# A change to a kernel

A Trainium2 kernel in raw Bass. Each change is traced through the code before it is run; then its result is given, and at the end why.

## The inputs

From the reference program:

~~~python
D_MODEL = 2048
BATCH = 1
SEQ = 512
DEPTH = 2
N_META = 16
N_MIXERS = 2
EPS = 1e-6
A_INNER = 2 * D_MODEL
A_HEADS = 8
A_HEAD_IN = A_INNER // A_HEADS
A_DV = A_HEAD_IN
A_DQK = A_HEAD_IN // 2
A_CONV = 4
A_CHUNK = 64
B_HEAD_DIM = 128
B_HEADS = D_MODEL // B_HEAD_DIM
B_INNER = B_HEADS * B_HEAD_DIM
B_QBLOCK = 128
N_A = (DEPTH + 1) // 2
N_B = DEPTH // 2
kernel_name = 'hybrid_mlstm_fox_meta'
_drawn_inputs = setup_inputs
def setup_inputs(seed: int = 0) -> dict:
    key = jax.random.key(seed)
    ks = jax.random.split(key, 24)
    nrm = jax.random.normal
    f32 = jnp.float32
    x = nrm(ks[0], (BATCH, SEQ, D_MODEL), f32)
    meta_tokens = nrm(ks[1], (N_META, D_MODEL), f32)
    a_norm = 1.0 + 0.02 * nrm(ks[2], (N_A, D_MODEL), f32)
    a_w_in = nrm(ks[3], (N_A, D_MODEL, 3 * A_INNER), f32) * D_MODEL ** -0.5
    a_conv_w = nrm(ks[4], (N_A, A_CONV, A_INNER), f32) * A_CONV ** -0.5
    a_conv_b = 0.02 * nrm(ks[5], (N_A, A_INNER), f32)
    a_w_q = nrm(ks[6], (N_A, A_HEADS, A_HEAD_IN, A_DQK), f32) * A_HEAD_IN ** -0.5
    a_w_k = nrm(ks[7], (N_A, A_HEADS, A_HEAD_IN, A_DQK), f32) * A_HEAD_IN ** -0.5
    a_w_v = nrm(ks[8], (N_A, A_HEADS, A_HEAD_IN, A_DV), f32) * A_HEAD_IN ** -0.5
    gate_in = 2 * A_HEADS * A_DQK + A_HEADS * A_DV
    a_w_gate = nrm(ks[9], (N_A, gate_in, 2 * A_HEADS), f32) * gate_in ** -0.5
    b_in = 0.1 * nrm(ks[10], (N_A, A_HEADS), f32)
    b_fg = jnp.linspace(3.0, 6.0, A_HEADS, dtype=f32)[None, :] + 0.1 * nrm(ks[11], (N_A, A_HEADS), f32)
    a_b_gate = jnp.concatenate([b_in, b_fg], axis=-1)
    a_head_norm = 1.0 + 0.02 * nrm(ks[12], (N_A, A_INNER), f32)
    a_skip = 1.0 + 0.02 * nrm(ks[13], (N_A, A_INNER), f32)
    a_w_out = nrm(ks[14], (N_A, A_INNER, D_MODEL), f32) * A_INNER ** -0.5
    b_norm = 1.0 + 0.02 * nrm(ks[15], (N_B, D_MODEL), f32)
    b_w_in = nrm(ks[16], (N_B, D_MODEL, 4 * B_INNER + B_HEADS), f32) * D_MODEL ** -0.5
    b_b_f = 3.0 + 0.5 * nrm(ks[17], (N_B, B_HEADS), f32)
    b_q_norm = 1.0 + 0.02 * nrm(ks[18], (N_B, B_HEAD_DIM), f32)
    b_k_norm = 1.0 + 0.02 * nrm(ks[19], (N_B, B_HEAD_DIM), f32)
    b_w_out = nrm(ks[20], (N_B, B_INNER, D_MODEL), f32) * B_INNER ** -0.5
    final_norm = 1.0 + 0.02 * nrm(ks[21], (D_MODEL,), f32)
    return {'x': x, 'meta_tokens': meta_tokens,
            'a_norm': a_norm, 'a_w_in': a_w_in, 'a_conv_w': a_conv_w, 'a_conv_b': a_conv_b,
            'a_w_q': a_w_q, 'a_w_k': a_w_k, 'a_w_v': a_w_v, 'a_w_gate': a_w_gate, 'a_b_gate': a_b_gate,
            'a_head_norm': a_head_norm, 'a_skip': a_skip, 'a_w_out': a_w_out,
            'b_norm': b_norm, 'b_w_in': b_w_in, 'b_b_f': b_b_f, 'b_q_norm': b_q_norm,
            'b_k_norm': b_k_norm, 'b_w_out': b_w_out, 'final_norm': final_norm}
def setup_inputs(seed=0):
    import zlib
    import numpy as np
    out = dict(_drawn_inputs(seed))
    spreads = {}
    factors = {'a_conv_b': 3.274,
     'a_head_norm': 5.773,
     'a_skip': 8.0,
     'b_norm': 8.0,
     'b_q_norm': 8.0,
     'b_k_norm': 8.0,
     'final_norm': 2.764}
    for name, (base, spread) in spreads.items():
        noise = np.random.default_rng([zlib.crc32(name.encode()), seed]).standard_normal(out[name].shape)
        drawn = base * np.exp(spread * noise) if base else spread * noise
        out[name] = __import__('jax').numpy.asarray(drawn.astype(out[name].dtype))
    for name, factor in factors.items():
        out[name] = (out[name] * factor).astype(out[name].dtype)
    return out
~~~

## The kernel

This version passes the check below. Parts that the changes do not touch are left out, as marked.

~~~python
from contextlib import ExitStack
import concourse.bass as bass
from concourse import mybir
F32 = mybir.dt.float32
F32R = mybir.dt.float32r
ALU = mybir.AluOpType
ACT = mybir.ActivationFunctionType
AX_X = mybir.AxisListType.X
ds = bass.ds
P = 128
BANK = 512
def hybrid_trunk(nc, x, meta_tokens, a_norm, a_w_in, a_conv_w, a_conv_b, a_w_q, a_w_k, a_w_v,
                 a_w_gate, a_b_gate, a_head_norm, a_skip, a_w_out, b_norm, b_w_in, b_b_f,
                 b_q_norm, b_k_norm, b_w_out, final_norm, out):
    _, SEQ, D = x.shape
    META = meta_tokens.shape[0]
    T = META + SEQ
    HT = T // 2
    HS = SEQ // 2
    KT = D // P
    AI = a_w_in.shape[2] // 3
    AH, DV, DQK = a_w_q.shape[1], a_w_q.shape[2], a_w_q.shape[3]
    CT = DV // P
    QT = DQK // P
    NG = a_w_gate.shape[2]
    BH, BD = b_b_f.shape[1], b_q_norm.shape[1]
    TAPS = a_conv_w.shape[1]
    EPS = 1e-6
    S_TILES = [(0, META)] + [(META + P * i, P) for i in range(SEQ // P)]
    NS = len(S_TILES)
    NT = SEQ // P
    E_OFF = [sum(T - s for s, _ in S_TILES[:j]) for j in range(NS + 1)]
# ... lines 33 to 35 left out
    A3_0 = A2_0 + AH * A2_PER
    B1_0 = A3_0 + 2 * KT
    B2_0 = B1_0 + 1 + BH * B1_PER
# ... lines 39 to 45 left out
    FT = AI // P
    C_CW, C_CB = 0, TAPS * FT
# ... lines 48 to 53 left out
    with ExitStack() as ctx:
        def sb(name, shape, dt=F32, scope=ctx):
            return scope.enter_context(nc.sbuf_tensor(name, shape, dt))
        def sem(name):
            return ctx.enter_context(nc.semaphore(name))
# ... lines 59 to 64 left out
        y_d = dram("y_scratch", [P, FT * T])
# ... lines 66 to 68 left out
        XH = sb("xh", [P, KT, T], F32R)
        XL = sb("xl", [P, KT, T], F32R)
# ... lines 71 to 74 left out
        ones = sb("ones", [P, P])
        causal01 = sb("causal01", [P, P])
        par = sb("par", [P, NPAR])
        rstd = sb("rstd", [P, T])
        rtmp = sb("rtmp", [P, T])
        eps_t = sb("eps", [P, 1])
        sq = [sb(f"sq{i}", [P, T]) for i in range(2)]
# ... lines 82 to 84 left out
        hT0 = sb("h0", [P, KT, T], scope=s0)
        x_nat = sb("x_nat", [P, NT, D], scope=s0)
        meta_nat = sb("meta_nat", [META, D], scope=s0)
# ... lines 88 to 101 left out
        wg = sb("wg", [P, 2 * QT + CT, NG], scope=s1)
        gacc = sb("gacc", [NG, T], scope=s1)
        bg = sb("bg", [NG, 1], scope=s1)
        s1.close()
# ... lines 106 to 116 stand in the diff
        th2 = [sb(f"th2{i}", [P, T], scope=s2) for i in range(2)]
        mix = sb("mix", [P, T], scope=s2)
        gate2 = sb("gate2", [P, T], scope=s2)
        yb = [sb(f"yb{i}", [P, T], scope=s2) for i in range(2)]
        aT = sb("aT", [P, NS, AH], scope=s2)
        s2.close()
        s2g = ExitStack()
        gr = {n: sb(f"gr_{n}", [AH, T], scope=s2g)
# ... lines 125 to 132 stand in the diff
        Y = sb("y", [P, BH, SEQ], scope=s4)
        QR = sb("q_raw", [P, SEQ], scope=s4)
# ... lines 135 to 146 left out
        th4 = sb("th4", [P, SEQ], scope=s4)
# ... lines 148 to 154 left out
        hT5 = sb("h5", [P, KT, T], scope=s5)
        o_nat = [sb(f"o_nat{i}", [P, BANK], scope=s5) for i in range(2)]
        s5.close()
        mm = [ctx.enter_context(nc.psum_tensor(f"mm{i}", [P, 2 * BANK], F32)) for i in range(2)]
        ax = [ctx.enter_context(nc.psum_tensor(f"ax{i}", [P, 2 * BANK], F32)) for i in range(2)]
        def halves(ps, n=HT, rows=P):
            return ps[0:rows, :].rearrange("p (a n) -> p a n", a=2)[:, :, 0:n]
# ... lines 162 to 167 stand in the diff
        (x_loaded, par_loaded, const_ready, ident0, par_tr, par_ready, x_tr, h_copied, h_stored, h_loaded,
         sq_ready, sumsq_done, ln_ready, rstd_ready, xt_ready, xh_ready, xl_ready) = (sem(n) for n in (
            "x_loaded", "par_loaded", "const_ready", "ident0", "par_tr", "par_ready", "x_tr", "h_copied",
# ... lines 171 to 186 left out
        y_stored = [sem(f"y_stored{i}") for i in range(2)]
        y_loaded, h_acc, h_stored2, h_loaded2 = (sem(n) for n in ("y_loaded", "h_acc", "h_stored2", "h_loaded2"))
# ... lines 189 to 200 left out
        w_q = a_w_q[0].rearrange("h (k p) m -> p (h k) m", p=P)
        w_k = a_w_k[0].rearrange("h (k p) m -> p (h k) m", p=P)
# ... lines 203 to 208 stand in the diff
        @block.sync
        def _(sp):
            def load(b, par_, src, cols=P, tiles=KT, at=0, done=None):
# ... lines 212 to 217 left out
            def load_qkv(h, par_):
                b = qkv_block(h)
                load(b, par_, w_k[:, ds(h * CT, CT), :], DQK, CT, DQK, wk_raw_ready)
                sp.wait_ge(wk_raw_ready, h * 16 + 16)
                load(b, par_, w_q[:, ds(h * CT, CT), :], DQK, CT)
                load(b + 1, 1 - par_, w_v[:, ds(h * CT, CT), :], DV, CT)
                if not (isinstance(h, int) and h == 0):
# ... lines 225 to 230 stand in the diff
            sp.wait_ge(h_stored, 16)
            with sp.Fori(1, AH) as h:
# ... lines 233 to 256 left out
        def _(pool):
# ... lines 258 to 303 left out
            def load_v_floor(h):
                src = v_d[ds(h, 1)].rearrange("a p n -> (a p) n")
# ... lines 306 to 318 left out
            with pool.Fori(0, AH - 1) as h:
                pool.wait_ge(e_arg, h * NS + NS)
                load_negm(h + 1)
                pool.wait_ge(sc_done, h * NS + NS)
                load_qk(h + 1)
                pool.wait_ge(pv_done, h * (1 + CT) + (1 + CT))
# ... lines 325 to 335 stand in the diff
            pool.wait_ge(h_acc, 2 * KT)
            pool.dma_start(h_d, flat(hT3[:, :, :])).then_inc(h_stored2, 16)
# ... lines 338 to 347 left out
        def _(act):
            def round_w(b, par_):
                if isinstance(b, int) and b >= BLOCKS:
                    return
                act.wait_ge(w_raw_ready[par_], b * 8 + (16 - 8 * par_))
                if not (isinstance(b, int) and b < 2):
                    act.wait_ge(blk_done, b - 1)
                act.activation(w_hi[par_][:, :], w_raw[par_][:, :], ACT.Copy).then_inc(w_hi_ready, 1)
            def inv_sqrt(src, dst, scale, tmp, n, view, ln, done):
                act.activation(view(tmp), src, ACT.Ln, bias=eps_t[:, 0:1], scale=scale).then_inc(ln, 1)
                act.wait_ge(ln, n)
                act.activation(dst, tmp, ACT.Exp, scale=-0.5).then_inc(done, 1)
# ... lines 360 to 363 left out
                    (b_q_norm[0], 1, 2, KT), (b_k_norm[0], 1, 2, KT + 1)]
            for src, n, t, at in rows:
# ... lines 366 to 380 stand in the diff
            act.wait_ge(sumsq_done, KT)
            inv_sqrt(halves(mm[1]), rstd[:, :], 1.0 / D, rtmp[:, :], 1, two, ln_ready, rstd_ready)
            for j in range(KT):
                act.wait_ge(xt_ready, j + 1)
                act.activation(XH[:, j, :], xt0[j % 2][:, :], ACT.Copy).then_inc(xh_ready, 1)
# ... lines 386 to 388 left out
            def conv_tile(h, c, n, npar):
# ... lines 390 to 392 left out
                src = halves(mm[p])
# ... lines 394 to 400 left out
                act.activation(two(conv[p][:, :]), src, ACT.Identity,
                               bias=par[:, ds(h * CT + (C_CB + c), 1)],
                               scale=par[:, ds(h * CT + (C_CW + (TAPS - 1) * FT + c), 1)]).then_inc(cv_aff, 1)
# ... lines 404 to 422 left out
            with act.Fori(1, AH) as h:
                b0 = xm_block(h, 0)
# ... lines 425 to 437 left out
            act.activation(gr["floor"][:, :], gr["m"][:, :], ACT.Exp, scale=-1.0).then_inc(gexp, 1)
# ... lines 439 to 449 stand in the diff
                        act.wait_ge(e_arg, h * NS + NS)
                        act.activation(EW[0:META, 0:T], EW[0:META, 0:T], ACT.Exp).then_inc(e_ready, 1)
                        act.activation(EW[:, T:], EW[:, T:], ACT.Exp).then_inc(e_ready, 1)
                for c in range(CT):
                    act.wait_ge(g_ready, h * (2 * CT) + (CT + c + 1))
                    if c >= 2:
                        act.wait_ge(sumg_done, h * CT + (c - 1))
                    act.activation(sq[c % 2][:, :], G[:, c, :], ACT.Square).then_inc(sqg_ready, 1)
                for c in range(CT):
                    k = CT + c
# ... lines 460 to 475 stand in the diff
            for f in range(2):
                act.wait_ge(y_loaded, 16 * (f + 1))
                act.wait_ge(blk_done, A3_0 + f * KT)
                round_x(y_in, 1 + f)
# ... lines 480 to 493 stand in the diff
            act.wait_ge(f_row, 2)
            act.activation(fg["e"][:, :], fg["abs"][:, :], ACT.Exp, scale=-1.0).then_inc(fexp, 1)
# ... lines 496 to 504 left out
            def head_b1(h, first, attend):
                b = h * B1_PER + (B1_0 + 1)
                q0 = B1_0 + 1
# ... lines 508 to 515 stand in the diff
                        softmax_exp(h - 1, i)
                act.wait_ge(blk_done, b + 2)
                act.activation(two(KR[:, :]), halves(mm[1]), ACT.Copy).then_inc(qkv4_ev, 1)
                act.activation(two(sq[1][:, :]), halves(mm[1]), ACT.Square).then_inc(sq4_ready, 1)
# ... lines 520 to 525 left out
                act.activation(two(VT[:, :]), halves(mm[0]), ACT.Copy).then_inc(qkv4_ev, 1)
                round_w(b + 4, q0 % 2)
# ... lines 528 to 534 stand in the diff
                act.wait_ge(r4_ready, h * 2 + 1)
                inv_sqrt(ax[0][:, 0:SEQ], rq[:, :], 1.0 / BD, rtmp[:, 0:SEQ], h * 2 + 2, lambda t: t, ln4_ready, r4_ready)
                round_w(b + 5, (q0 + 1) % 2)
            head_b1(0, True, False)
            with act.Fori(1, BH) as h:
                head_b1(h, False, True)
            for i in range(NT):
# ... lines 542 to 557 stand in the diff
                    act.wait_ge(out_stored[n % 2], 16 * (n // 2))
                act.activation(o_nat[n % 2][:, :], ax[n % 2][:, 0:BANK], ACT.Copy).then_inc(o_ready, 1)
# ... lines 560 to 564 left out
        def _(dve):
            def low_w(b, par_):
                if isinstance(b, int) and b >= BLOCKS:
                    return
                dve.wait_ge(w_hi_ready, b + 1)
                dve.tensor_tensor(w_lo[par_][:, :], w_raw[par_][:, :], w_hi[par_][:, :].bitcast(F32),
                                  ALU.subtract).then_inc(w_lo_ready, 1)
# ... lines 572 to 578 left out
            def norm_tile(src, j, gain, xt, base):
                if j >= 2:
                    dve.wait_ge(xl_ready, xl_base + j - 1)
                dve.scalar_tensor_tensor(out=xt[j % 2][:, :], in0=src, scalar=gain, in1=rstd[:, :],
                                         op0=ALU.mult, op1=ALU.mult).then_inc(xt_ready, 1)
            def low_x(src, j, n=T):
# ... lines 585 to 590 stand in the diff
                if j < KT:
                    norm_tile(hT0[:, j, :], j, par[:, C_AN + j:C_AN + j + 1], xt0, 0)
# ... lines 593 to 639 left out
            with dve.Fori(1, AH) as h:
                b0 = xm_block(h, 0)
# ... lines 642 to 673 left out
            dve.tensor_tensor(gr["m"][:, :], gr["B"][:, :], gr["M"][:, :], ALU.add).then_inc(grow, 1)
            dve.tensor_scalar(gr["negm"][:, :], gr["M"][:, :], -1.0, None, ALU.mult).then_inc(grow, 1)
            dve.wait_ge(a_tr, 1)
# ... lines 677 to 719 stand in the diff
                    dve.scalar_tensor_tensor(out=G[:, c, :], in0=OT[:, c, :], scalar=1.0, in1=G[:, c, :],
                                             op0=ALU.add, op1=ALU.mult).then_inc(g_ready, 1)
                low_w(b + 6, 0)
                dve.wait_ge(rstd_ready, h + 2)
                dve.wait_ge(xc_loaded, h * 16 + 16)
                for c in range(CT):
# ... lines 726 to 732 left out
                    dve.scalar_tensor_tensor(out=mix[:, :], in0=xcl2[:, c, :],
                                             scalar=par[:, ds(h * CT + (C_SK + c), 1)], in1=mix[:, :],
                                             op0=ALU.mult, op1=ALU.add).then_inc(mix_ready, 1)
                    dve.wait_ge(th2_ready, h * CT + (c + 1))
                    dve.scalar_tensor_tensor(out=two(gate2[:, :]), in0=two(th2[c % 2][:, :]), scalar=1.0,
# ... lines 738 to 747 stand in the diff
                for j in range(KT):
                    low_x(y_in[:, j, :], j)
                dve.wait_ge(h_loaded, 16)
                with dve.Fori(0, KT // 2) as i:
                    for k in range(2):
# ... lines 753 to 756 left out
                        row = hT3[:, ds(i * 2 + k, 1), :].rearrange("p a (b n) -> p (a b) n", b=2)
# ... lines 758 to 784 left out
            def softmax_in(p_, i):
                w = S_TILES[i + 1][0] + P
                ps, at = ((ax[0], 0), (ax[0], BANK), (ax[1], 0), (ax[0], X0))[i]
                src = ps[:, at:at + w]
# ... lines 789 to 808 left out
            def take_pt(p_, i):
                dve.wait_ge(ptr_done, p_ * (NT + 1) + (i + 1))
                if i < NT:
                    w = (i + 1) * P
                    src = ax[1][:, 0:w] if i % 2 else ax[1][:, BANK:BANK + w]
# ... lines 814 to 816 left out
            def head_b1(h, proj, attend, p_):
                b = h * B1_PER + (B1_0 + 1)
                q0 = B1_0 + 1
# ... lines 820 to 837 left out
                if attend:
                    dve.wait_ge(pv4_done, p_ + 1)
                    row = Y[:, ds(p_, 1), :].rearrange("p a n -> p (a n)")
                    dve.scalar_tensor_tensor(out=row, in0=ax[1][:, BANK:BANK + SEQ], scalar=0.5, in1=row,
# ... lines 842 to 849 stand in the diff
                    dve.tensor_copy(vm4[:, :], ax[0][0:META, BANK:BANK + BD]).then_inc(vn4_ev, 1)
                    dve.wait_ge(r4_ready, h * 2 + 1)
                    dve.scalar_tensor_tensor(out=KH[:, :], in0=KR[:, :], scalar=par[:, C_KN:C_KN + 1], in1=rstd[:, :],
                                             op0=ALU.mult, op1=ALU.mult).then_inc(hat_ready, 1)
# ... lines 854 to 863 left out
            for j in range(KT):
                low_x(Y[:, j, :], j, SEQ)
            dve.wait_ge(h_loaded2, 16)
# ... lines 867 to 874 stand in the diff
                for k in range(2):
# ... lines 876 to 880 left out
            for j in range(KT):
                dve.scalar_tensor_tensor(out=hT5[:, j, META:T], in0=hT5[:, j, META:T],
                                         scalar=par[:, C_FN + j:C_FN + j + 1], in1=rstd[:, 0:SEQ],
# ... lines 884 to 908 stand in the diff
                pe.transpose(mm[0][:, t * P:t * P + n], par_rows[0:n, t, :], ident[0:n, 0:n]).then_inc(par_tr, 1)
            pe.wait_ge(x_loaded, 16 * (NT + 1))
            for j in range(KT + 1):
# ... lines 912 to 917 stand in the diff
                        t = pe.transpose(ps[:, BANK + i * P:BANK + (i + 1) * P], x_nat[:, i, j * P:(j + 1) * P], ident[:, :])
                    t.then_inc(x_tr, 1)
# ... lines 920 to 935 left out
            def qkv_tiles(h, par_):
# ... lines 937 to 939 left out
                first = isinstance(h, int) and h == 0
# ... lines 941 to 947 left out
                for j in range(NJ):
# ... lines 949 to 955 left out
                    p_ = par_ if j < 2 * QT else 1 - par_
                    col = j % (2 * QT) * P
                    xh, xl = (xch, xcl) if j < 2 * QT else (xmh, xml)
# ... lines 959 to 965 stand in the diff
                        pe.sem_inc(blk_done, 1)
# ... lines 967 to 995 left out
            for i, (s, n) in enumerate(S_TILES):
                t = pe.transpose(ax[0][0:n, i * AH:(i + 1) * AH], gr["a"][:, s:s + n], ident[0:AH, 0:AH])
# ... lines 998 to 1045 stand in the diff
                        pe.wait_ge(ot_ready, h * CT + (c + 3))
                    else:
                        pe.wait_ge(gate2_ready, h * CT + (c - 1))
                    blockmm(b + k, k % 2, mm[k % 2])
                    if c == 0:
# ... lines 1051 to 1072 stand in the diff
                w = S_TILES[i + 1][0] + P
                q = QH[:, i * P:(i + 1) * P]
                if i < 3:
                    at = (ax[0][:, 0:w], ax[0][:, BANK:BANK + w], ax[1][:, 0:w])[i]
# ... lines 1077 to 1092 left out
            def head_b1(h, proj, attend, p_, first=False):
                b = h * B1_PER + (B1_0 + 1)
                q0 = B1_0 + 1
# ... lines 1096 to 1102 stand in the diff
                    pe.wait_ge(ln4_ready, p_ * 2 + 2)
                    for i in range(3):
# ... lines 1105 to 1118 left out
                if attend:
# ... lines 1120 to 1123 left out
                    pe.wait_ge(pt_ev, p_ * (NT + 1) + 2)
                    transpose_p(p_, 3)
# ... lines 1126 to 1132 stand in the diff
                        pe.wait_ge(pt_ev, p_ * (NT + 1) + (NT + 1))
                    pe.matmul(ax[0][:, 0:SEQ], ones[:, :], sq[0][:, 0:SEQ], start=True, stop=True).then_inc(sum4_done, 1)
# ... lines 1135 to 1143 left out
                if proj:
# ... lines 1145 to 1148 left out
                    pe.transpose(ax[0][0:META, BANK:BANK + P], VT[:, 0:META], ident[:, :]).then_inc(vtr4, 1)
            head_b1(0, True, False, 0, True)
            with pe.Fori(1, BH) as h:
# ... lines 1152 to 1162 stand in the diff
                if n >= 2:
                    pe.wait_ge(o_ready, n - 1)
# ... lines 1165 to 1187 left out
~~~

## The check

Each version is built for the chip and then run in the instruction-level simulator with its race detector on. The run must end, and the outputs must be finite and agree with the reference within bounds. A version can fail by a data race, a semaphore race, a deadlock, NaN or inf, wrong values, a read of memory that it has not written, or a refusal by the build. The simulator fills memory that was never written with NaN and refuses most reads of bytes that still belong to an earlier tile.

## Change 1, to the kernel above

~~~diff
--- before.py
+++ after.py
@@ -106,11 +106,11 @@
         s2 = ExitStack()
         qk2 = sb("qk2", [P, 2 * QT, T], scope=s2)
         v2 = sb("v2", [P, NS, DV], scope=s2)
-        xcl2 = sb("xc_load", [P, CT, T], scope=s2)
+        EW = sb("ew", [P, E_OFF[NS]], scope=s2)
         negm_b = sb("negm_b", [P, T], scope=s2)
         floor_b = sb("floor_b", [P, T], scope=s2)
-        EW = sb("ew", [P, E_OFF[NS]], scope=s2)
         OT = sb("ot", [P, CT, T], scope=s2)
+        xcl2 = sb("xc_load", [P, CT, T], scope=s2)
         G = sb("g", [P, CT, T], scope=s2)
         dn = sb("dn", [P, T], scope=s2)
         rd = sb("rd", [P, T], scope=s2)
@@ -125,8 +125,8 @@
               for n in ("ig", "f", "abs", "e", "lf", "B", "a", "M", "negm", "m", "floor", "one")}
         s2g.close()
         s3 = ExitStack()
+        y_in = sb("y_in", [P, KT, T], scope=s3)
         hT3 = sb("h3", [P, KT, T], scope=s3)
-        y_in = sb("y_in", [P, KT, T], scope=s3)
         xt3 = [sb(f"xt3{i}", [P, T], scope=s3) for i in range(2)]
         s3.close()
         s4 = ExitStack()
@@ -162,6 +162,7 @@
         def two(ap):
             return ap.rearrange("p (a n) -> p a n", a=2)
         X0 = BANK - META
+        SCORES_AT = ((ax[0], X0), (ax[1], 0), (ax[1], BANK), (ax[0], 0), (ax[0], BANK))
         w_raw_ready = [sem(f"w_raw_ready{i}") for i in range(2)]
         wk_raw_ready = sem("wk_raw_ready")
         w_hi_ready, w_lo_ready, blk_done = sem("w_hi_ready"), sem("w_lo_ready"), sem("blk_done")
@@ -203,6 +204,9 @@
         w_v = a_w_v[0].rearrange("h (k p) m -> p (h k) m", p=P)
         w_g = a_w_gate[0].rearrange("(r p) g -> p r g", p=P)
         Z_B = 3 * BH * BD + BH
+        def wait(eng, semaphore, value):
+            if not (isinstance(value, int) and value <= 0):
+                eng.wait_ge(semaphore, value)
         def flat(t):
             return t.rearrange("p a b -> p (a b)")
         block = ctx.enter_context(nc.Block())
@@ -225,6 +229,9 @@
                     sp.wait_ge(gate_mm, h)
                 for r, n, at in ((0, QT, 0), (AH * QT, QT, QT), (2 * AH * QT, CT, 2 * QT)):
                     sp.dma_start(wg[:, at:at + n, :], w_g[:, ds(h * n + r, n), :]).then_inc(wg_loaded, 16)
+            sp.dma_start(meta_nat[:, :], meta_tokens).then_inc(x_loaded, 16)
+            for i in range(NT):
+                sp.dma_start(x_nat[:, i, :], x[0, i * P:(i + 1) * P, :]).then_inc(x_loaded, 16)
             for c in range(CT):
                 load_xm(0, c)
             sp.wait_ge(xl_ready, KT)
@@ -325,11 +332,13 @@
                 load_v_floor(h + 1)
                 store_y(h)
                 load_xc(h + 1)
+            for i in range(2):
+                pool.wait_ge(y_stored[i], 16 * AH * CT // 4)
+            pool.wait_ge(g_ready, 2 * CT * AH)
+            pool.dma_start(flat(y_in[:, :, :]), y_d[:, 0:KT * T]).then_inc(y_loaded, 16)
             store_y(AH - 1)
             for i in range(2):
                 pool.wait_ge(y_stored[i], 16 * AH * CT // 2)
-            pool.wait_ge(sumg_done, AH)
-            pool.dma_start(flat(y_in[:, :, :]), y_d[:, 0:KT * T]).then_inc(y_loaded, 16)
             pool.dma_start(flat(hT3[:, :, :]), h_d).then_inc(h_loaded, 16)
             pool.wait_ge(xl_ready, 2 * KT)
             pool.dma_start(flat(y_in[:, :, :]), y_d[:, KT * T:2 * KT * T]).then_inc(y_loaded, 16)
@@ -366,15 +375,11 @@
                 act.dma_start(par_rows[at:at + n, t, :],
                               src.rearrange("(j p) -> j p", p=P)).then_inc(par_loaded, 16)
             act.dma_start(bf[:, :], b_b_f[0].rearrange("(g a) -> g a", a=1)).then_inc(par_loaded, 16)
-            act.dma_start(meta_nat[:, :], meta_tokens).then_inc(x_loaded, 16)
-            for i in range(NT):
-                act.dma_start(x_nat[:, i, :], x[0, i * P:(i + 1) * P, :]).then_inc(x_loaded, 16)
             round_w(0, 0)
             round_w(1, 1)
             act.wait_ge(ident0, 5)
             for j in range(KT):
                 act.wait_ge(x_tr, j + 1)
-                act.activation(hT0[:, j, :], ax[j % 2][:, X0:2 * BANK], ACT.Copy).then_inc(h_copied, 1)
                 if j >= 2:
                     act.wait_ge(sumsq_done, j - 1)
                 act.activation(sq[j % 2][:, :], ax[j % 2][:, X0:2 * BANK], ACT.Square).then_inc(sq_ready, 1)
@@ -439,11 +444,11 @@
             act.wait_ge(v_stored, 32 * AH)
             for i in range(2):
                 act.wait_ge(xc_stored[i], 16 * AH * CT // 2)
-            with act.Fori(0, AH) as h:
+            def head_a2(h):
                 b = h * A2_PER + A2_0
                 for c in range(CT):
                     act.wait_ge(blk_done, b + (c + 1))
-                    act.wait_ge(g_ready, h * (2 * CT))
+                    wait(act, g_ready, h * (2 * CT))
                     act.activation(two(OT[:, c, :]), halves(mm[c % 2]), ACT.Tanh, scale=0.5).then_inc(ot_ready, 1)
                     round_w(b + (c + 2), c % 2)
                     if c == 0:
@@ -460,16 +465,19 @@
                     if c == 0:
                         round_w(b + (k + 2), 0)
                         act.wait_ge(sumg_done, h * CT + CT)
-                        act.wait_ge(y_ready, h * CT)
-                        inv_sqrt(halves(ax[1]), rstd[:, :], 0.25 / DV, rtmp[:, :], h + 2, two, ln_ready, rstd_ready)
+                        wait(act, y_ready, h * CT)
+                        inv_sqrt(halves(ax[0]), rstd[:, :], 0.25 / DV, rtmp[:, :], h + 2, two, ln_ready, rstd_ready)
                     act.wait_ge(blk_done, b + (k + 1))
                     if c < 2:
-                        act.wait_ge(gate2_ready, h * CT)
+                        wait(act, gate2_ready, h * CT)
                     else:
                         act.wait_ge(gate2_ready, h * CT + (c - 1))
                     act.activation(two(th2[c % 2][:, :]), halves(mm[k % 2]), ACT.Tanh, scale=0.5).then_inc(th2_ready, 1)
                     if c > 0:
                         round_w(b + (k + 2), c % 2)
+            head_a2(0)
+            with act.Fori(1, AH) as h:
+                head_a2(h)
             def round_x(src, use, n=T):
                 for j in range(KT):
                     act.activation(XH[:, j, 0:n], src[:, j, :], ACT.Copy).then_inc(xh_ready, 1)
@@ -480,14 +488,13 @@
                 with act.Fori(0, KT // 2) as i:
                     for k in range(2):
                         round_w(i * 2 + (A3_0 + f * KT + 2 + k), k)
-            for j in range(KT):
-                if j == 0:
-                    act.wait_ge(h_acc, 2 * KT)
-                if j >= 2:
-                    act.wait_ge(sumsq_done, KT + j - 1)
-                act.activation(sq[j % 2][:, :], hT3[:, j, :], ACT.Square).then_inc(sq_ready, 1)
+                        if f:
+                            act.wait_ge(h_acc, i * 2 + (KT + k + 1))
+                            act.wait_ge(sumsq_done, i * 2 + (KT + k - 1))
+                            row = hT3[:, ds(i * 2 + k, 1), :].rearrange("p a n -> p (a n)")
+                            act.activation(sq[k][:, :], row, ACT.Square).then_inc(sq_ready, 1)
             act.wait_ge(sumsq_done, 2 * KT)
-            inv_sqrt(halves(mm[1]), rstd[:, :], 1.0 / D, rtmp[:, :], AH + 2, two, ln_ready, rstd_ready)
+            inv_sqrt(halves(ax[0]), rstd[:, :], 1.0 / D, rtmp[:, :], AH + 2, two, ln_ready, rstd_ready)
             for j in range(KT):
                 act.wait_ge(xt_ready, KT + j + 1)
                 act.activation(XH[:, j, :], xt3[j % 2][:, :], ACT.Copy).then_inc(xh_ready, 1)
@@ -508,8 +515,8 @@
                 act.wait_ge(blk_done, b + 1)
                 if not first:
                     act.wait_ge(hat_ready, h * 2)
-                act.activation(two(QR[:, :]), halves(mm[0], HS), ACT.Copy).then_inc(qkv4_ev, 1)
-                act.activation(two(sq[0][:, 0:SEQ]), halves(mm[0], HS), ACT.Square).then_inc(sq4_ready, 1)
+                act.activation(QR[:, :], mm[0][:, 0:SEQ], ACT.Copy).then_inc(qkv4_ev, 1)
+                act.activation(sq[0][:, 0:SEQ], mm[0][:, 0:SEQ], ACT.Square).then_inc(sq4_ready, 1)
                 round_w(b + 2, q0 % 2)
                 if attend:
                     for i in range(3):
@@ -528,7 +535,7 @@
                 act.wait_ge(blk_done, b + 4)
                 if not first:
                     act.wait_ge(gate4_ready, h)
-                act.activation(two(th4[:, :]), halves(mm[1], HS), ACT.Tanh, scale=0.5).then_inc(th4_ready, 1)
+                act.activation(th4[:, :], mm[1][:, 0:SEQ], ACT.Tanh, scale=0.5).then_inc(th4_ready, 1)
                 act.wait_ge(sum4_done, h * 2 + 1)
                 inv_sqrt(halves(mm[0]), rstd[:, :], 1.0 / BD, rtmp[:, :], h * 2 + 1, two, ln4_ready, r4_ready)
                 act.wait_ge(sum4_done, h * 2 + 2)
@@ -542,16 +549,20 @@
                 softmax_exp(BH - 1, i)
             act.wait_ge(y4_ready, BH)
             round_x(Y, 4, SEQ)
+            def tile_b2(i, k, more=True):
+                if more:
+                    round_w(i * 2 + (B2_0 + 2 + k), (B2_0 + k) % 2)
+                act.wait_ge(h_acc, i * 2 + (2 * KT + k + 1))
+                act.wait_ge(sumsq_done, i * 2 + (2 * KT + k - 1))
+                row = hT5[:, ds(i * 2 + k, 1), META:T].rearrange("p a n -> p (a n)")
+                act.activation(sq[k][:, 0:SEQ], row, ACT.Square).then_inc(sq_ready, 1)
             with act.Fori(0, KT // 2 - 1) as i:
                 for k in range(2):
-                    round_w(i * 2 + (B2_0 + 2 + k), (B2_0 + k) % 2)
-            act.wait_ge(h_acc, 3 * KT)
-            for j in range(KT):
-                if j >= 2:
-                    act.wait_ge(sumsq_done, 2 * KT + j - 1)
-                act.activation(sq[j % 2][:, 0:SEQ], hT5[:, j, META:T], ACT.Square).then_inc(sq_ready, 1)
+                    tile_b2(i, k)
+            for k in range(2):
+                tile_b2(KT // 2 - 1, k, False)
             act.wait_ge(sumsq_done, 3 * KT)
-            inv_sqrt(halves(mm[1], HS), rstd[:, 0:SEQ], 1.0 / D, rtmp[:, 0:SEQ], AH + 3, two, ln_ready, rstd_ready)
+            inv_sqrt(ax[0][:, 0:SEQ], rstd[:, 0:SEQ], 1.0 / D, rtmp[:, 0:SEQ], AH + 3, lambda t: t, ln_ready, rstd_ready)
             for n in range(NT * KT // CT):
                 act.wait_ge(out_tr, n + 1)
                 if n >= 2:
@@ -585,6 +596,9 @@
                 dve.wait_ge(xh_ready, xl_base + j + 1)
                 dve.tensor_tensor(XL[:, j, 0:n], src, XH[:, j, 0:n].bitcast(F32), ALU.subtract).then_inc(xl_ready, 1)
             xl_base = 0
+            for j in range(KT):
+                dve.wait_ge(x_tr, j + 1)
+                dve.tensor_copy(hT0[:, j, :], ax[j % 2][:, X0:2 * BANK]).then_inc(h_copied, 1)
             dve.wait_ge(rstd_ready, 1)
             dve.wait_ge(h_copied, KT)
             for j in range(KT + 1):
@@ -677,43 +691,42 @@
             dve.tensor_copy(aT[0:META, 0, :], ax[0][0:META, 0:AH]).then_inc(grow, 1)
             dve.tensor_copy(flat(aT[:, 1:NS, :]), ax[0][:, AH:NS * AH]).then_inc(grow, 1)
             dve.wait_ge(grow, 12)
-            with dve.Fori(0, AH) as h:
+            def head_a2(h):
                 b = h * A2_PER + A2_0
                 dve.wait_ge(negm_loaded, h * 16 + 16)
-                dve.wait_ge(pv_done, h * (1 + CT))
+                wait(dve, pv_done, h * (1 + CT))
                 for j, (s, n) in enumerate(S_TILES):
                     dve.tensor_scalar(EW[0:n, E_OFF[j]:E_OFF[j + 1]], negm_b[0:n, s:T],
                                       aT[0:n, j, ds(h, 1)], 0.0, ALU.add, ALU.min).then_inc(e_arg, 1)
                 low_w(b + 2, 0)
-                low_w(b + 3, 1)
                 dve.wait_ge(e_ready, h * 2 + 2)
                 for j, (s, n) in enumerate(S_TILES):
                     dg = EW[0:n, E_OFF[j]:E_OFF[j] + n]
                     dve.tensor_tensor(dg, dg, causal01[0:n, 0:n], ALU.mult).then_inc(e_diag, 1)
                 for j, (s, n) in enumerate(S_TILES):
+                    if j == 3:
+                        low_w(b + 3, 1)
                     dve.wait_ge(sc_done, h * NS + (j + 1))
                     if j == 0:
                         dve.wait_ge(e_diag, h * NS + NS)
-                        src = ax[0][0:n, X0:2 * BANK]
-                    else:
-                        src = ax[j % 2][0:n, BANK:BANK + T - s]
+                    ps, at = SCORES_AT[j]
                     row = EW[0:n, E_OFF[j]:E_OFF[j + 1]]
-                    dve.scalar_tensor_tensor(out=row, in0=src, scalar=float(DQK) ** -0.5, in1=row,
+                    dve.scalar_tensor_tensor(out=row, in0=ps[0:n, at:at + T - s], scalar=float(DQK) ** -0.5, in1=row,
                                              op0=ALU.mult, op1=ALU.mult).then_inc(w_ready, 1)
                 low_w(b + 4, 0)
-                low_w(b + 5, 1)
                 dve.wait_ge(floor_loaded, h * 16 + 16)
                 dve.wait_ge(pv_done, h * (1 + CT) + 1)
-                dve.scalar_tensor_tensor(out=two(dn[:, :]), in0=halves(ax[0]), scalar=-1.0, in1=two(floor_b[:, :]),
+                dve.scalar_tensor_tensor(out=two(dn[:, :]), in0=halves(ax[1]), scalar=-1.0, in1=two(floor_b[:, :]),
                                          op0=ALU.mult, op1=ALU.max).then_inc(dn_ready, 1)
                 dve.wait_ge(dn_ready, h * 2 + 1)
-                dve.tensor_tensor(two(dn[:, :]), halves(ax[0]), two(dn[:, :]), ALU.max).then_inc(dn_ready, 1)
+                dve.tensor_tensor(two(dn[:, :]), halves(ax[1]), two(dn[:, :]), ALU.max).then_inc(dn_ready, 1)
                 dve.wait_ge(dn_ready, h * 2 + 2)
                 dve.reciprocal(rd[:, :], dn[:, :]).then_inc(rd_ready, 1)
+                low_w(b + 5, 1)
                 dve.wait_ge(rd_ready, h + 1)
                 for c in range(CT):
                     dve.wait_ge(pv_done, h * (1 + CT) + (c + 2))
-                    dve.tensor_tensor(two(G[:, c, :]), halves(ax[(c + 1) % 2]), two(rd[:, :]), ALU.mult).then_inc(g_ready, 1)
+                    dve.tensor_tensor(two(G[:, c, :]), halves(ax[c % 2]), two(rd[:, :]), ALU.mult).then_inc(g_ready, 1)
                 dve.wait_ge(ot_ready, h * CT + CT)
                 dve.wait_ge(g_ready, h * (2 * CT) + CT)
                 for c in range(CT):
@@ -738,10 +751,13 @@
                                              in1=halves(mm[k % 2]), op0=ALU.add, op1=ALU.mult).then_inc(gate2_ready, 1)
                     dve.wait_ge(gate2_ready, h * CT + (c + 1))
                     dve.wait_ge(mix_ready, h * (2 * CT) + (2 * c + 2))
-                    dve.wait_ge(y_stored[c % 2], h * (8 * CT) + (c // 2) * 16)
+                    wait(dve, y_stored[c % 2], h * (8 * CT) + (c // 2) * 16)
                     dve.tensor_tensor(yb[c % 2][:, :], mix[:, :], gate2[:, :], ALU.mult).then_inc(y_ready, 1)
                     if c < CT - 1:
                         low_w(b + (k + 3), (k + 3) % 2)
+            head_a2(0)
+            with dve.Fori(1, AH) as h:
+                head_a2(h)
             for f in range(2):
                 xl_base = KT * (1 + f)
                 dve.wait_ge(y_loaded, 16 * (f + 1))
@@ -842,8 +858,8 @@
                                              op0=ALU.mult, op1=ALU.mult).then_inc(y4_ready, 1)
                 if proj:
                     dve.wait_ge(th4_ready, h + 1)
-                    row = Y[:, ds(h, 1), :].rearrange("p a (b n) -> p (a b) n", b=2)
-                    dve.scalar_tensor_tensor(out=row, in0=two(th4[:, :]), scalar=1.0, in1=halves(mm[1], HS),
+                    row = Y[:, ds(h, 1), :].rearrange("p a n -> p (a n)")
+                    dve.scalar_tensor_tensor(out=row, in0=th4[:, :], scalar=1.0, in1=mm[1][:, 0:SEQ],
                                              op0=ALU.add, op1=ALU.mult).then_inc(gate4_ready, 1)
                     dve.wait_ge(vtr4, h * 2 + 2)
                     dve.tensor_copy(flat(vn4[:, :, :]), ax[1][:, 0:NT * BD]).then_inc(vn4_ev, 1)
@@ -867,8 +883,8 @@
             def add_b2(i, k, more=True):
                 b = i * 2 + (B2_0 + k)
                 dve.wait_ge(blk_done, b + 1)
-                row = hT5[:, ds(i * 2 + k, 1), META:T].rearrange("p a (b n) -> p (a b) n", b=2)
-                dve.tensor_tensor(row, row, halves(mm[k], HS), ALU.add).then_inc(h_acc, 1)
+                row = hT5[:, ds(i * 2 + k, 1), META:T].rearrange("p a n -> p (a n)")
+                dve.tensor_tensor(row, row, mm[k][:, 0:SEQ], ALU.add).then_inc(h_acc, 1)
                 if more:
                     low_w(b + 2, (B2_0 + k) % 2)
             with dve.Fori(0, KT // 2 - 1) as i:
@@ -884,25 +900,33 @@
                                          op0=ALU.mult, op1=ALU.mult).then_inc(hn_ready, 1)
         @block.tensor
         def _(pe):
-            def three(ps, wh, wl, xh, xl, t0, n, first, last):
+            ALL = ((0, 0, HT), (BANK, HT, HT))
+            REAL = ((0, META, SEQ),)
+            PACKED = ((0, 0, SEQ),)
+            def three(ps, wh, wl, xh, xl, spans, first, last):
                 for k, (w, v) in enumerate(((wh, xh), (wh, xl), (wl, xh))):
-                    for a in range(2):
-                        i = pe.matmul(ps[:, a * BANK:a * BANK + n], w, v[:, t0 + a * n:t0 + (a + 1) * n],
+                    for at, t0, n in spans:
+                        i = pe.matmul(ps[:, at:at + n], w, v[:, t0:t0 + n],
                                       start=first and k == 0, stop=last and k == 2)
                 return i
-            def blockmm(b, par_, ps, t0=0, n=HT, fresh=None):
+            def blockmm(b, par_, ps, spans=ALL, fresh=None):
                 pe.wait_ge(w_lo_ready, b + 1)
                 for k in range(KT):
                     if fresh is not None:
                         pe.wait_ge(xl_ready, fresh + k + 1)
                     i = three(ps, w_hi[par_][:, k * P:(k + 1) * P], w_lo[par_][:, k * P:(k + 1) * P],
-                              XH[:, k, :], XL[:, k, :], t0, n, k == 0, k == KT - 1)
+                              XH[:, k, :], XL[:, k, :], spans, k == 0, k == KT - 1)
                 i.then_inc(blk_done, 1)
             def full_sum(ps, src, n, first=True, last=True):
                 for a in range(2):
                     i = pe.matmul(ps[:, a * BANK:a * BANK + n], ones[:, :], src[:, a * n:(a + 1) * n],
                                   start=first, stop=last)
                 return i
+            def sum_squares(n, buf, spans, first, last):
+                pe.wait_ge(sq_ready, n + 1)
+                for at, t0, w in spans:
+                    i = pe.matmul(ax[0][:, at:at + w], ones[:, :], sq[buf][:, t0:t0 + w], start=first, stop=last)
+                i.then_inc(sumsq_done, 1)
             pe.wait_ge(const_ready, 3)
             pe.wait_ge(par_loaded, 16 * 10)
             for t, n in enumerate((P, P, NPAR - 2 * P)):
@@ -912,6 +936,7 @@
                 if j < KT:
                     if j >= 2:
                         pe.wait_ge(sq_ready, j - 1)
+                        pe.wait_ge(h_copied, j - 1)
                     ps = ax[j % 2]
                     pe.transpose(ps[:, X0:BANK], meta_nat[:, j * P:(j + 1) * P], ident[0:META, 0:META])
                     for i in range(NT):
@@ -959,7 +984,7 @@
                     for k in range(CT):
                         at = k * CT * P + col
                         i = three(ax[j % 2], w_hi[p_][:, at:at + P], w_lo[p_][:, at:at + P],
-                                  xh[:, k, :], xl[:, k, :], 0, HT, k == 0, k == CT - 1)
+                                  xh[:, k, :], xl[:, k, :], ALL, k == 0, k == CT - 1)
                     if j % (2 * QT) == 2 * QT - 1:
                         i.then_inc(qkv_mm, 1)
                         pe.wait_ge(qkv_mm, h * NJ + (j + 1))
@@ -998,48 +1023,54 @@
             t.then_inc(a_tr, 1)
             pe.wait_ge(grow, 12)
             pe.wait_ge(gacc_ready, AH + 1)
-            with pe.Fori(0, AH) as h:
+            def scores_a2(h, j):
+                s, n = S_TILES[j]
+                ps, at0 = SCORES_AT[j]
+                if j == 0:
+                    pe.wait_ge(qk_loaded, h * 16 + 16)
+                    wait(pe, ln_ready, h + 1)
+                    wait(pe, g_ready, h * (2 * CT))
+                if j == 3:
+                    pe.wait_ge(w_ready, h * NS + 1)
+                for at, t0, w in ([(X0, 0, META), (BANK, META, SEQ)] if j == 0 else [(at0, s, T - s)]):
+                    for k in range(QT):
+                        i = pe.matmul(ps[0:n, at:at + w], qk2[:, QT + k, s:s + n],
+                                      qk2[:, k, t0:t0 + w], start=k == 0, stop=k == QT - 1)
+                i.then_inc(sc_done, 1)
+            def over_s(ps, stationary):
+                for j, (s, n) in enumerate(S_TILES):
+                    for a in range(2):
+                        lo, hi = max(s, a * HT), (a + 1) * HT
+                        if lo >= hi:
+                            continue
+                        last = not any(max(s2, a * HT) < hi for s2, _ in S_TILES[j + 1:])
+                        i = pe.matmul(ps[:, a * BANK + lo - a * HT:a * BANK + HT], stationary(j, n),
+                                      EW[0:n, E_OFF[j] + lo - s:E_OFF[j] + hi - s], start=j == 0, stop=last)
+                i.then_inc(pv_done, 1)
+            def head_a2(h):
                 b = h * A2_PER + A2_0
                 for c in range(CT):
                     if c < 2:
-                        pe.wait_ge(gate2_ready, h * CT)
+                        wait(pe, gate2_ready, h * CT + (c - 1))
                     else:
                         pe.wait_ge(ot_ready, h * CT + (c - 1))
                     blockmm(b + c, c % 2, mm[c % 2])
+                    if c == 0:
+                        for j in range(3):
+                            scores_a2(h, j)
                     if c == 1:
-                        pe.wait_ge(qk_loaded, h * 16 + 16)
-                        for j, (s, n) in enumerate(S_TILES):
-                            if j < 2:
-                                pe.wait_ge(rstd_ready, h + 1)
-                                pe.wait_ge(g_ready, h * (2 * CT))
-                            else:
-                                pe.wait_ge(w_ready, h * NS + (j - 1))
-                            ranges = ([(X0, 0, META), (BANK, META, SEQ)] if j == 0 else [(BANK, s, T - s)])
-                            for at, t0, w in ranges:
-                                for k in range(QT):
-                                    i = pe.matmul(ax[j % 2][0:n, at:at + w], qk2[:, QT + k, s:s + n],
-                                                  qk2[:, k, t0:t0 + w], start=k == 0, stop=k == QT - 1)
-                            i.then_inc(sc_done, 1)
-                for c in range(-1, CT):
-                    u = c + 1
-                    if u == 0:
+                        for j in range(3, NS):
+                            scores_a2(h, j)
+                    if c == 2:
                         pe.wait_ge(w_ready, h * NS + NS)
-                        pe.wait_ge(v_loaded, h * 32 + 32)
-                    if u == 2:
+                        over_s(ax[1], lambda j, n: ones[0:n, :])
+                pe.wait_ge(v_loaded, h * 32 + 32)
+                for c in range(CT):
+                    if c == 1:
                         pe.wait_ge(dn_ready, h * 2 + 2)
-                    if u > 2:
-                        pe.wait_ge(g_ready, h * (2 * CT) + (u - 2))
-                    ps = ax[u % 2]
-                    for j, (s, n) in enumerate(S_TILES):
-                        w = ones[0:n, :] if c < 0 else v2[0:n, j, c * P:(c + 1) * P]
-                        for a in range(2):
-                            lo, hi = max(s, a * HT), (a + 1) * HT
-                            if lo >= hi:
-                                continue
-                            last = not any(max(s2, a * HT) < hi for s2, _ in S_TILES[j + 1:])
-                            i = pe.matmul(ps[:, a * BANK + lo - a * HT:a * BANK + HT], w,
-                                          EW[0:n, E_OFF[j] + lo - s:E_OFF[j] + hi - s], start=j == 0, stop=last)
-                    i.then_inc(pv_done, 1)
+                    if c > 1:
+                        pe.wait_ge(g_ready, h * (2 * CT) + (c - 1))
+                    over_s(ax[c % 2], lambda j, n: v2[0:n, j, c * P:(c + 1) * P])
                 for c in range(CT):
                     k = CT + c
                     if c < 2:
@@ -1051,22 +1082,27 @@
                         pe.wait_ge(g_ready, h * (2 * CT) + CT)
                         for c2 in range(CT):
                             pe.wait_ge(sqg_ready, h * CT + (c2 + 1))
-                            full_sum(ax[1], sq[c2 % 2], HT, c2 == 0, c2 == CT - 1).then_inc(sumg_done, 1)
-            def out_blocks(b0, count0, loop, n, fresh):
+                            full_sum(ax[0], sq[c2 % 2], HT, c2 == 0, c2 == CT - 1).then_inc(sumg_done, 1)
+            head_a2(0)
+            with pe.Fori(1, AH) as h:
+                head_a2(h)
+            def out_blocks(b0, acc0, spans, fresh, sq0=None):
                 for k in range(2):
-                    blockmm(b0 + k, (b0 + k) % 2, mm[k], n=n, fresh=fresh if k == 0 else None)
+                    blockmm(b0 + k, (b0 + k) % 2, mm[k], spans, fresh if k == 0 else None)
+                if sq0 is not None:
+                    sum_squares(sq0, 0, spans, True, False)
                 with pe.Fori(1, KT // 2) as i:
                     for k in range(2):
-                        pe.wait_ge(h_acc, i * 2 + (count0 + k - 1))
-                        blockmm(i * 2 + (b0 + k), (b0 + k) % 2, mm[k], n=n)
+                        pe.wait_ge(h_acc, i * 2 + (acc0 + k - 1))
+                        blockmm(i * 2 + (b0 + k), (b0 + k) % 2, mm[k], spans)
+                        if sq0 is not None:
+                            sum_squares(i * 2 + (sq0 + k - 1), 1 - k, spans, False, False)
+                if sq0 is not None:
+                    sum_squares(sq0 + KT - 1, 1, spans, False, True)
             pe.wait_ge(gate2_ready, AH * CT)
-            out_blocks(A3_0, 0, True, HT, KT)
+            out_blocks(A3_0, 0, ALL, KT)
             pe.wait_ge(h_acc, KT)
-            out_blocks(A3_0 + KT, KT, True, HT, 2 * KT)
-            pe.wait_ge(h_acc, 2 * KT)
-            for j in range(KT):
-                pe.wait_ge(sq_ready, KT + j + 1)
-                full_sum(mm[1], sq[j % 2], HT, j == 0, j == KT - 1).then_inc(sumsq_done, 1)
+            out_blocks(A3_0 + KT, KT, ALL, 2 * KT, KT)
             pe.wait_ge(rstd_ready, AH + 2)
             blockmm(B1_0, B1_0 % 2, mm[1], fresh=3 * KT)
             def scores(p_, i):
@@ -1096,7 +1132,7 @@
                 if proj:
                     if not first:
                         pe.wait_ge(ln4_ready, h * 2 - 1)
-                    blockmm(b, q0 % 2, mm[0], META, HS)
+                    blockmm(b, q0 % 2, mm[0], REAL)
                 if attend:
                     pe.wait_ge(hat_ready, p_ * 2 + 2)
                     pe.wait_ge(vn4_ev, p_ * 2 + 2)
@@ -1126,7 +1162,7 @@
                     transpose_p(p_, NT)
                 if proj:
                     pe.wait_ge(sq4_ready, h * 2 + 2)
-                    blockmm(b + 3, (q0 + 1) % 2, mm[1], META, HS)
+                    blockmm(b + 3, (q0 + 1) % 2, mm[1], REAL)
                     pe.wait_ge(qkv4_ev, h * 3 + 3)
                     full_sum(mm[0], sq[1], HT).then_inc(sum4_done, 1)
                     if attend:
@@ -1152,11 +1188,8 @@
                 head_b1(h, True, True, h - 1)
             head_b1(BH, False, True, BH - 1)
             pe.wait_ge(y4_ready, BH)
-            out_blocks(B2_0, 2 * KT, True, HS, 4 * KT)
-            pe.wait_ge(h_acc, 3 * KT)
-            for j in range(KT):
-                pe.wait_ge(sq_ready, 2 * KT + j + 1)
-                full_sum(mm[1], sq[j % 2], HS, j == 0, j == KT - 1).then_inc(sumsq_done, 1)
+            out_blocks(B2_0, 2 * KT, PACKED, 4 * KT, 2 * KT)
+            pe.wait_ge(ln_ready, AH + 3)
             for n in range(NT * KT // CT):
                 i, jg = n % NT, n // NT
                 pe.wait_ge(hn_ready, (jg + 1) * CT)
~~~

### Trace

1. Hunks in order.
- s2: EW and xcl2 swap places. s3: y_in now comes before hT3. SBUF totals unchanged.
- New `SCORES_AT` (banks of ax[0], ax[1]) and `wait` helper, which skips non-positive integer values.
- The x and meta loads (x_loaded) move from act to sp.
- pool: first y_in load moves earlier, behind y_stored and g_ready; the sumg_done wait is dropped.
- act: the hT0 copy out of ax[j % 2] is removed; the Square stays.
- act head_a2: head 0 peeled, inv_sqrt source ax[1] to ax[0].
- act A3 and B2: squares move into the block loops, inv_sqrt from ax[0].
- act b1: mm[0], mm[1] read as [:, 0:SEQ].
- dve: new hT0 copy loop (x_tr, h_copied).
- dve head_a2: peeled, SCORES_AT sources, low_w moved, ax parity swapped.
- dve b1, add_b2: flat 512-column views.
- pe: spans, sum_squares, h_copied wait, scores_a2, over_s, out_blocks with sq0, final ln_ready wait.

2. Numbers. T = 528, HT = 264, KT = 16, AH = 8, CT = 4, QT = 2, NS = 5, NT = 4, X0 = 496. The ranges ax[..][:, 496:1024] cover the last 16 columns of bank 0 and all of bank 1 of that tensor.

3. The hT0 copy. Before the change both readers of ax[j % 2] sat on act, one queue. Now:
- pe: the transposes into `ps = ax[j % 2]`, then `t.then_inc(x_tr, 1)`.
- act: `act.wait_ge(x_tr, j + 1)`, for j >= 2 `act.wait_ge(sumsq_done, j - 1)`, then `act.activation(sq[j % 2][:, :], ax[j % 2][:, X0:2 * BANK], ACT.Square)`.
- dve: `dve.wait_ge(x_tr, j + 1)`, then `dve.tensor_copy(hT0[:, j, :], ax[j % 2][:, X0:2 * BANK])`.

Is the write-after-read side covered? For j = 2, pe waits sq_ready >= 1 and h_copied >= 1 before overwriting ax[0]; for j = 15, both >= 14, which covers tile 13 in ax[1]. That side closes on `pe.wait_ge(h_copied, j - 1)`.

4. Are the two readers ordered against each other? For j = 0, act has passed round_w(0, 0), round_w(1, 1) and ident0, then needs only x_tr >= 1. dve needs only x_tr >= 1. Both read ax[0] columns 496 to 1023 on all 128 partitions. For j = 7, act additionally waits sumsq_done >= 6, a pe count that follows the squares; pe's h_copied wait reaches only tile j - 2 when tile j is written. The act loop, printed whole, holds no wait on h_copied; the dve loop, printed whole, holds no wait on sq_ready. For j = 15 the picture is unchanged. The Trainium skill, page "PSUM — Partial Sum Buffer", states that two different engines on one bank and quadrant at once raise a collision error, a ScalarE read against a VectorE read included, and that colliding readers mostly get wrong data. All 16 trips hold such an unordered pair, released by the same increment. This is a PSUM bank conflict.

5. x loads on sp. Five DMAs give x_loaded = 80, and pe waits `16 * (NT + 1)` = 80, the full total. They are issued before load_xm(0, c), with no printed wait ahead of them. The count agrees.

6. SBUF overlay of s2 and s3, in elements per partition, taking both scopes from one base (the allocation rule is not printed). s2: qk2 0 to 2112, v2 to 4672, EW (528 + 512 + 384 + 256 + 128 = 1808) to 6480, negm_b to 7008, floor_b to 7536, OT to 9648, xcl2 to 11760, G after. y_in spans 0 to 8448, covering qk2, v2, EW, negm_b, floor_b and part of OT. The load waits g_ready >= 64, the last increment of head 7, which follows the OT reads and pv_done of that head. xcl2 and G lie beyond 8448. hT3 covers xcl2 and G, and its load waits y_stored >= 128 each, after the last yb. Both loads are covered.

7. The early y_d read. Columns 0 to KT*T are tiles 0 to 15, heads 0 to 3. Each head adds 32 per semaphore, so 16*8*4//4 = 128 is four heads, and 16*8*4//2 = 256 is eight; the figure 128 given for hT3 in step 6 is corrected to 256. At this point pool has issued stores for heads 0 to 6. Could later stores fill the count of 128? dve waits y_stored[c % 2] before refilling yb, so one store per semaphore is in flight, and g_ready >= 64 follows dve's waits at 192 and 208 in head 6. The data has landed. store_y itself is left out.

8. Scores, A2. Tile 0: ax[0] columns 496 to 1023; tile 1: ax[1] bank 0, width 512; tile 2: ax[1] bank 1; tile 3: ax[0] bank 0, width 256; tile 4: ax[0] bank 1, width 128. Tiles 3 and 4 follow `w_ready >= h * NS + 1`, the completed dve read of tile 0. The previous head's inv_sqrt read of ax[0] is the Ln with n = h + 1, matched by `wait(pe, ln_ready, h + 1)`; G reads are covered by g_ready >= 8h. Each matmul stays in one bank.

9. over_s. The ones sum into ax[1] waits w_ready >= 5h + 5. pv_done order: sum, then c = 0..3, as dve counts (5h + 1, 5h + c + 2). c = 0 writes ax[0], free since w_ready; c = 1 writes ax[1] after dn_ready >= 2h + 2; c = 2 waits g_ready >= 8h + 1; c = 3 waits 8h + 2. full_sum into ax[0] waits g_ready >= 8h + 4. The gate wait 4h - 1 for mm[0] covers gate c = 2 of the previous head, 4h for mm[1] covers c = 3.

10. Deadlock from moved low_w? pe order: block b, scores 0 to 2, block b+1, scores 3 and 4, block b+2. low_w(b+3) at j = 3 needs round_w(b+3), which needs blk_done >= b + 2, block b+1, which precedes scores 3 and needs only low_w(b+1) from earlier. low_w(b+4) needs block b+2, which needs low_w(b+2), issued first. low_w(b+5) needs block b+3, preceded by the ones sum; available. No cycle appears.

11. sum_squares. A3, f = 1: square of tile t waits h_acc >= 17 + t and sumsq_done >= 15 + t; t = 2 needs 17, the sum of tile 0 from sq[0]. pe sums tile 0, then tiles 2i + k - 1 from sq[1 - k] (i = 1: tiles 1, 2; i = 7: 13, 14), then tile 15 from sq[1]. Total 32 matches. round_w for block t + 2 needs block t only, so no cycle. B2 repeats this with offsets 32 and one 512-column span. The start flag is set once per bank.

12. Final stage. pe waits ln_ready >= 11, the Ln read of ax[0], before the output transposes. The b1 views write and read mm[..][:, 0:512] consistently through REAL and PACKED.

13. Weighing. Steps 5 to 12 close on printed lines. Step 4 stays open: ScalarE and VectorE read the same PSUM banks after one shared x_tr increment, with no order between them, from j = 0 in the first phase. The forecast is a data race of the bank-conflict kind, met before any other changed code.

Verdict before the run: it fails with a data race (chance of passing: 22 in 100).

### Result

The version failed with a data race.

~~~text
PsumBankConflict: PSUM bank conflict (core 0): DVE READ(ax0) and the earlier Activation READ(ax0) both use PSUM bank 4, partitions 0-31, and nothing orders them: the earlier instruction is Activation instruction #13 and engine DVE is only synchronized with Activation instructions through #12.
Prior Instruction I-611 : ACT Activation wait:S[x_tr]>=1 out=[dt.float32@sq0_set:[[528, 128], [1, 528]]] in=[dt.float32@ax0_set+496:[[1024, 128], [1, 528]], 0, 1, 0] func=ActivationFunctionType.Square  update:S[sq_ready]++1
[cut]
~~~

## Trying a fix

Step 4 found this: the message's Activation READ(ax0), instruction #13, is the `Square` into `sq0`, and DVE's READ is the `hT0` copy; DVE knows Activation only through #12. While `act` and `dve` both read `ax[j % 2]`, a repair needs one reader to wait for the other; `sq_ready >= j + 1` keeps the copy on `dve`.

~~~diff
--- before.py
+++ after.py
@@ -599,4 +599,5 @@
             for j in range(KT):
                 dve.wait_ge(x_tr, j + 1)
+                dve.wait_ge(sq_ready, j + 1)
                 dve.tensor_copy(hT0[:, j, :], ax[j % 2][:, X0:2 * BANK]).then_inc(h_copied, 1)
             dve.wait_ge(rstd_ready, 1)
~~~

Square `j` raises `sq_ready` to `j + 1`, so each copy starts after it; `pe` still waits for `h_copied` before reusing the tensor. No cycle appears: Square `j` needs `sumsq_done >= j - 1`, which `pe` gives in trip `j - 1`, and no copy is needed for that trip beyond tile `j - 3`. Counts and space stay unchanged. A second fault in the reordered A2, A3 or B2 phases could still show, though steps 8 to 12 close on printed lines. Chance of passing: 83 in 100.

The patched version passed the check.

The pass confirms the cause and cures the fault: the copy of each tile now starts after its Square, so one engine at a time reads that tensor's banks (not run on a chip). It gives up the free start of the copy after `x_tr`; `dve` stays the copier. While `act` and `dve` both read `ax[j % 2]`, the fault requires an order between the two reads, in either direction; with this one `pe`'s own `sq_ready` wait before the transposes is implied by `h_copied`. That trip `j - 1` gives the sum rests on left-out lines.

## Why change 1 failed

The rule is in the Trainium skill, "PSUM — Partial Sum Buffer": two engines on one bank and quadrant at once raise PSUM_COLLISION, reads against reads included. Before the change the copy and the Square stood in the one queue of `act`, so no second engine read `ax` here. On a chip harm comes when the two reads overlap: status 1004 and mostly wrong data.

The trace in hindsight. The forecast was right, and step 4 decided it. Step 1 said that `EW` and `xcl2` "swap places"; `xcl2` now stands behind `OT`, while `EW` stood before it, and step 6 uses the right order. Step 6 said the `hT3` load "waits y_stored >= 128 each"; the value is 16*8*4//2 = 256, as step 7 corrected. Step 10 said block b+1 "needs only low_w(b+1)"; it also waits `gate2_ready >= 4h` from the previous head, which leaves the no-cycle finding intact. Step 6 rested on a guessed common base for s2 and s3, step 7 on the left-out `store_y`, steps 10 and 11 on the left-out body of `load` (`round_w` waits for `w_raw_ready`), step 12 partly on left-out output transposes; so step 13 and the try said too much with "close on printed lines". Step 12 named `PACKED` for the b1 views; b1 uses `REAL`, and `PACKED` serves only the B2 blocks. Step 13 put the fault "before any other changed code"; the moved loads of step 5 come earlier, since the transposes wait for `x_loaded`. The patched version keeps the code of steps 5 to 12 unchanged and passes, which settles those doubts for the simulator only. No second fault showed.

To carry over. When a change leaves any two of TensorE, ScalarE and VectorE with accesses to the same PSUM bank and quadrant, check that a wait, or a chain of waits, orders the two accesses, whichever columns they touch; a shared wait on the producer's increment does not order two readers, and read against read collides when the two overlap in time.
